# A change to a kernel

A Trainium2 kernel in raw Bass. Each change is traced through the code before it is run; then its result is given, and at the end why.

## The inputs

From the reference program:

~~~python
D_MODEL = 1024
BATCH = 1
SEQ = 256
DEPTH = 2
HEAD_DIM = 64
N_HEADS = D_MODEL // HEAD_DIM
D_FF = 4 * D_MODEL
DECAY_LORA = 64
AAA_LORA = 64
GATE_LORA = 160
N_SHIFT_MIX = 6
BLOCK_Q = 128
N_A_LAYERS = DEPTH // 2
N_B_LAYERS = DEPTH - N_A_LAYERS
NORM_EPS = 1e-6
GN_EPS = 64e-5
N_MIXERS = 2
NEG = -1e30
D_FF_2 = 4 * D_MODEL
RET_HEADS = 4
RET_DK = D_MODEL // RET_HEADS
RET_DV = 2 * RET_DK
RET_CHUNK = 128
RET_THETA = 10000.0
RET_IN = 2 * RET_HEADS * RET_DK + 2 * RET_HEADS * RET_DV
MOBA_HEADS = 8
MOBA_DH = D_MODEL // MOBA_HEADS
MOBA_BLOCK = 256
MOBA_TOPK = 3
MOBA_QCHUNK = 8
ROPE_THETA = 500000.0
ROPE_DIM = MOBA_DH // 4
MOBA_IN = 3 * MOBA_HEADS * MOBA_DH
_drawn_inputs = setup_inputs
def setup_inputs(seed=0):
    out = dict(first_inputs(seed))
    for name, value in second_inputs(seed + 1).items():
        if name != "x":
            out[name + "_2"] = value
    return out
def setup_inputs(seed=0):
    import zlib
    import numpy as np
    out = dict(_drawn_inputs(seed))
    spreads = {}
    factors = {'rwkv_w1': 8.0,
     'rwkv_w2': 8.0,
     'rwkv_a0': 2.977,
     'rwkv_a1': 3.052,
     'rwkv_a2': 3.171,
     'rwkv_k_k': 4.025,
     'rwkv_lnx_w': 2.787,
     'rwkv_lnx_b': 5.155,
     'kv_norm_g': 2.99,
     'k_norm_g': 5.84,
     'attn_norm_g': 5.918,
     'q_norm_g': 6.089,
     'ln_mlp_post_1_2': 2.787,
     'ln_mix_post_1_2': 2.904}
    for name, (base, spread) in spreads.items():
        noise = np.random.default_rng([zlib.crc32(name.encode()), seed]).standard_normal(out[name].shape)
        drawn = base * np.exp(spread * noise) if base else spread * noise
        out[name] = __import__('jax').numpy.asarray(drawn.astype(out[name].dtype))
    for name, factor in factors.items():
        out[name] = (out[name] * factor).astype(out[name].dtype)
    return out
~~~

## The kernel

This version passes the check below. Parts that the changes do not touch are left out, as marked.

~~~python
from contextlib import ExitStack
import numpy as np
import concourse.bass as bass
from concourse import mybir
F32 = mybir.dt.float32
F32R = mybir.dt.float32r
ACT = mybir.ActivationFunctionType
ALU = mybir.AluOpType
AXX = mybir.AxisListType.X
P = 128
D = 1024
T = 256
FF = 4096
MT = T // P
KT = D // P
RAW_RING, SPLIT_RING = 4, 2
UK, UN = 4, 512
NH = 16
HD = 64
# ... lines 20 to 37 left out
    for name, kt, nn in GEMMS:
# ... lines 39 to 50 left out
U0, CHUNK0, READ_COUNT, UNITS = plan()
# ... lines 52 to 55 left out
TURNS = [("rwkv", "rwkv_norm_g", 8, True, 0), ("rwo", None, 8, False, 0), ("mlp0", "mlp_norm_g0", 8, True, 0),
# ... lines 57 to 60 left out
TI = {t[0]: i for i, t in enumerate(TURNS)}
def turn_counts():
    turned, split, normed, b, s, n = [], [], [], 0, 0, 0
    for name, _, kt, norm, _ in TURNS:
# ... lines 65 to 71 left out
TURNED0, SPLIT0, NORM0 = turn_counts()
# ... lines 73 to 75 left out
FEEDS = ("rwo", "mlp0", "kv", "attn", "mlp1", "ret", "mlp2", "moba", "mlp3")
# ... lines 77 to 80 left out
def turn_slot(name, b):
    return (TURNS[TI[name]][4] * KT + 2 * b) % (2 * KT)
def constants():
    f = np.float32
    i = np.arange(P)
    c = {"ident": np.eye(P, dtype=f)}
# ... lines 87 to 121 left out
CONST_KEEP = ["ident", "pair_masks", "scan_masks", "head_window", "causal"]
def build(nc, a, out):
    with ExitStack() as ctx:
# ... lines 125 to 129 left out
        raw = sb("raw", [P, RAW_RING, UK, UN])
        whi = sb("whi", [P, SPLIT_RING, UK, UN], F32R)
        wlo = sb("wlo", [P, SPLIT_RING, UK, UN], F32R)
        XHL = sb("XHL", [P, 2 * KT, 2, T], F32R)
        XH, XL = XHL[:, :, 0], XHL[:, :, 1]
# ... lines 135 to 137 left out
        ident = keep["ident"]
# ... lines 139 to 143 left out
        arena = sb("arena", [P, NA])
        psum = [ctx.enter_context(nc.psum_tensor(f"bank{i}", [P, 512], F32)) for i in range(8)]
# ... lines 146 to 150 left out
            if len(dims) == 1:
                return v
            return v.rearrange(f"p ({' '.join(names)}) -> p {' '.join(names)}", **dict(zip(names, dims)))
        def gain(name, k):
            i = VECS.index(name)
# ... lines 156 to 161 stand in the diff
        post_ss = small[:, 8:12].rearrange("p (m n) -> p m n", m=2)
        post_ms, post_sd, post_rstd = small[:, 12:14], small[:, 14:16], small[:, 16:18]
        eps_col = small[:, 22:23]
        norm_v, norm_w = small[:, 24:26], small[:, 26:28]
        bonus = small[:, 32:64]
        key_rest = small[:, 120:128]
        state_scale = small[:, 160:184].rearrange("p (k j) -> p k j", j=3)
        gn_mean, gn_var = small[:, 72:80], small[:, 88:96]
        XN, JUNK = at(4096, MT, D), at(6144, 2, UN)
# ... lines 171 to 181 left out
        rT, kT, V, G = at(14592, KT, T), at(16640, KT, T), at(18688, MT, D), at(20736, MT, D)
# ... lines 183 to 191 left out
        Y = at(0, MT, D)
# ... lines 193 to 195 left out
        KEYS = [[at(10496 + 512 * (2 * i + e), UN) for e in range(2)] for i in range(2)]
        SR, SA = at(12544, UN), [at(13056, UN), at(23040, UN)]
        S0 = [at(9760, KT, HD), at(16128, KT, HD)]
        W = at(23808, D)
        KKSQ, KKR = at(14592, KT, T), at(20736, KT, T)
        SPREAD0 = at(14592, KT, P)
        BONUS = raw[:, 2].rearrange("p k (a t) -> p (k a) t", a=2)
        YQS = [raw[:, 2, 0], raw[:, 2, 0]] + [at(10496, UN)] * 2
# ... lines 204 to 209 stand in the diff
        SPREAD = at(23040, KT, P)
        fK, fKP, fV, fQ = at(0, KT, T), at(8240, NH, T), at(12336, MT, D), at(14384, KT, T)
        fSQ, negc, frn = at(16432, KT, T), at(18480, T), at(18736, T)
        fQ2 = [fQ, fSQ]
        wf, fz, fl = at(18992, KT, NH), at(19120, T), at(19376, T)
# ... lines 215 to 224 left out
        PTMP = at(22272, 2, MT, UN)
# ... lines 226 to 232 left out
        hi_done, lo_done, unit_used = sem("hi_done"), sem("lo_done"), sem("unit_used")
# ... lines 234 to 242 left out
        turned, turned_hi, turned_lo, hT_ready = sem("turned"), sem("turned_hi"), sem("turned_lo"), sem("hT_ready")
# ... lines 244 to 251 left out
        dve_step, pool_step = sem("dve_step"), sem("pool_step")
# ... lines 253 to 265 left out
        strict_half, strict_prod, rhs_prod, rhs_ready, sa_prod, sa_ready, y_prod, y_ready, keys_turned, keys_ready = (sem(n) for n in (
            "strict_half", "strict_prod", "rhs_prod", "rhs_ready", "sa_prod", "sa_ready", "y_prod", "y_ready",
# ... lines 268 to 272 left out
        y_centred, y_squared, gn_ms, gn_sd, y_done, gate_ready = (sem(n) for n in (
            "y_centred", "y_squared", "gn_ms", "gn_sd", "y_done", "gate_ready"))
# ... lines 275 to 285 left out
        def _(sp):
            def load_unit(name, u, row):
                if u >= RAW_RING:
                    sp.wait_ge(lo_done, 2 * (u - RAW_RING + 1))
                sp.dma_start(raw[:, u % RAW_RING].rearrange("p k n -> p (k n)"), a["w_" + name][row])\
                    .then_inc(raw_landed[u % RAW_RING], 16)
            for q in range(4):
                m, f = q % 2, q // 2
                sp.dma_start(X[:, m, f * UN:(f + 1) * UN], a["x"][:, m, f * UN:(f + 1) * UN]).then_inc(x_in[q], 16)
            sp.dma_start(vecs[:, :, :].rearrange("p v k -> p (v k)"), a["vecs"]).then_inc(vecs_in, 16)
            sp.dma_start(ident[:, :], a["ident"]).then_inc(ident_in, 16)
# ... lines 297 to 333 left out
        def _(act):
            done = [0]
            def hi_unit(u):
                act.wait_ge(raw_landed[u % RAW_RING], raw_full(u))
                for e in range(2):
                    ks = slice(e * UK // 2, (e + 1) * UK // 2)
                    if u >= SPLIT_RING:
                        act.wait_ge(unit_used, 2 * (u - SPLIT_RING) + e + 1)
                    act.activation(whi[:, u % SPLIT_RING, ks], raw[:, u % RAW_RING, ks], ACT.Copy).then_inc(hi_done, 1)
# ... lines 343 to 359 left out
            def norm_first():
# ... lines 361 to 367 left out
                for f in range(2):
                    s = slice(f * UN, (f + 1) * UN)
                    act.activation(XN[:, 1, s], X[:, 1, s], ACT.Copy, scale=norm_rstd[:, 1:2]).then_inc(xn_act, 1)
            def fetch(func, i=0):
                act.activation(small[:, i:i + 1], eps_col, func)
            def turn_hi(name, banks=None):
                i = TI[name]
                _, g, kt, _, half = TURNS[i]
                for b in banks or range(kt // 2):
                    act.wait_ge(turned, TURNED0[i] + b + 1)
                    if name == "attn":
                        act.wait_ge(turned_lo, SPLIT0[TI["kv"]] + b + 1)
                    src = bank_kt(turn_bank(name, b))
                    if g is None:
                        x = turn_slot(name, b)
                        act.activation(XH[:, x:x + 2], src, ACT.Copy).then_inc(turned_hi, 1)
                        continue
                    for j in range(2):
                        k = 2 * b + j
                        ins = act.activation(XH[:, half * KT + k], src[:, j], ACT.Copy, scale=gain(g, k))
                    ins.then_inc(turned_hi, 1)
            def read_chunk(name, n, put, ahead=False):
# ... lines 390 to 392 left out
                act.wait_ge(unit_used, 2 * (ue))
# ... lines 394 to 415 left out
            def mlp(i, after):
                b, name, t0 = U0[f"mlp{i}"], f"mlp{i}", 4 * MLP_STEPS * i
                def low_half(t):
                    if t % 4 < 3:
                        act.wait_ge(up_done, (t0 + t) // 4 * 3 + t % 4 + 1)
                    else:
                        act.wait_ge(unit_used, 2 * (b + (t - 3 if t > 3 else 2)))
                    if t0 + t >= 4:
                        act.wait_ge(up_sum, t0 + t - 3)
                    act.activation(UPL[:, t % 4], psum[up_bank(t)][:, T:2 * T], ACT.Copy).then_inc(up_low, 1)
                def hidden_hi(t):
                    act.wait_ge(square_done, t0 + t + 1)
                    act.activation(XH[:, KT + t % 8], HID[:, t % 4], ACT.Copy).then_inc(h_hi, 1)
# ... lines 429 to 450 left out
            def post_norm(i, u_of, bank0):
                order = squares_order(i)
                hi_upto(u_of(0) + 1)
                for q, (n, m) in enumerate(order):
# ... lines 455 to 459 left out
                    else:
                        act.wait_ge(unit_used, 2 * (u_of(n)))
# ... lines 462 to 487 left out
            def attention(a0, heads, L, E, PT, name):
                for h in range(1, heads + 1):
                    if h < heads:
                        head_exp(a0, h, L, E)
                    if h >= 1:
# ... lines 493 to 496 left out
                        act.activation(PT[:, g % 2], psum[2 + g % 2][:, 0:384], ACT.Copy).then_inc(pt_ready, 1)
# ... lines 498 to 501 left out
            def first_turned(b):
                act.wait_ge(turned, b + 1)
# ... lines 504 to 507 left out
            def first_to_hi(b):
                act.wait_ge(first_mixed, b + 1)
                act.activation(XH[:, 2 * b:2 * b + 2], XM[0][:, 2 * b:2 * b + 2], ACT.Copy).then_inc(first_hi, 1)
# ... lines 511 to 518 left out
            def mix_to_hi(order, half):
                act.wait_ge(mixed, order)
                act.activation(XH[:, half * KT:(half + 1) * KT], XM[order % 2], ACT.Copy).then_inc(mix_hi, 1)
# ... lines 522 to 553 left out
            act.activation(lwT, sT, ACT.Copy, scale=-float(np.exp(-0.5))).then_inc(lw_ready, 1)
# ... lines 555 to 574 left out
            for b in range(4):
                act.wait_ge(lora2, 8 + b + 1)
                act.activation(G[:, b // 2, (b % 2) * UN:(b % 2 + 1) * UN], psum[4 + b][:, :], ACT.Copy)\
# ... lines 578 to 581 left out
            def betas(c):
                for f in range(2):
                    act.wait_ge(first_masked, 2 * c + f + 1)
                    act.activation(MB[:, f], psum[4 + f][:, :].rearrange("p (h s) -> p h s", h=KT), ACT.Copy)\
                        .then_inc(beta_ready, 1)
            betas(0)
            def norm_square(r):
                act.wait_ge(y_centred, r + 1)
                act.activation(YQS[r], Y[:, r // 2, (r % 2) * UN:(r % 2 + 1) * UN], ACT.Square).then_inc(y_squared, 1)
            def norm_root(r):
                act.wait_ge(gn_ms, r + 1)
                act.activation(gn_var, gn_var, ACT.Sqrt).then_inc(gn_sd, 1)
            def group_norm(r):
                norm_square(r)
                norm_root(r)
            def right_side(j, g):
# ... lines 598 to 601 left out
                s = slice(g * T, (g + 1) * T)
                act.activation(SR[:, s], psum[4 + g][:, j % 2 * T:(j % 2 + 1) * T], ACT.Copy).then_inc(rhs_ready, 1)
            def solved(j, g):
                act.wait_ge(sa_prod, 2 * j + g + 1)
                s = slice(g * T, (g + 1) * T)
                act.activation(SA[j % 2][:, s], psum[SOLVED[g]][:, 0:T], ACT.Copy).then_inc(sa_ready, 1)
            def value_keys(c):
                act.wait_ge(keys_turned, 2 * c + 1)
                rows = half(0) if c else slice(0, P)
                for f in range(2):
                    act.activation(KEYS[0][f][rows], psum[f][rows, :], ACT.Copy).then_inc(keys_ready, 1)
            def rate_keys(c):
                act.wait_ge(keys_turned, 2 * c + 2)
                for blk in range(1 if c else 2):
                    act.activation(KEYS[1][blk], psum[2 + blk][:, :], ACT.Copy, scale=-1.0).then_inc(keys_ready, 1)
            def outputs(c, g):
                act.wait_ge(y_prod, c + 1)
                y = Y[:, c, g * UN:(g + 1) * UN].rearrange("p (k f d) -> p f k d", k=4, f=2)
# ... lines 620 to 625 stand in the diff
                else:
                    act.wait_ge(kappa_ready, 1)
                for i in range(5):
                    for f in range(2):
                        act.wait_ge(half_prod, 10 * c + 2 * i + f + 1)
                        act.activation(PM[:, f], psum[4 + f][:, :].rearrange("p (h s) -> p h s", h=KT), ACT.Copy)\
# ... lines 632 to 634 left out
                    if c == 0 and i == 4:
                        hi_upto(U0["rwo"] + 2)
                    if c and i == 1:
                        norm_square(0)
                    if c and i == 3:
                        norm_root(0)
                if c == 0:
                    act.wait_ge(bonus_sum, 1)
                    act.activation(rn, psum[7][:, 0:T], ACT.Copy).then_inc(bonus_copied, 1)
                right_side(2 * c, 0)
                value_keys(c)
                if c == 0:
                    act.wait_ge(bonus_turned, 1)
                    for q in range(2):
                        act.activation(
                            bonus[:, q * NH:(q + 1) * NH].rearrange("p (b j f) -> p j b f", b=2, j=4),
                            psum[7][:, T + q * P:T + (q + 1) * P].rearrange("p (j w) -> p j w", j=4)[:, :, 0:4]
# ... lines 652 to 674 stand in the diff
            turn_hi("mlp0", (2, 3))
            mlp(0, "kv")
            turn_hi("kv", (2, 3))
            hi_upto(U0["fk"] + 3)
            turn_hi("attn")
# ... lines 680 to 687 left out
            act.activation(WFH, wf.rearrange("p k n -> p (k n)"), ACT.Copy).then_inc(wf_hi, 1)
# ... lines 689 to 699 left out
            act.wait_ge(rstd_done, NORM0[TI["kv"]] + 1)
# ... lines 701 to 706 left out
            turn_hi("fo", (0, 1))
            hi_upto(U0["fo"] + 3)
            turn_hi("fo", (2, 3))
            hi_upto(U0["fo"] + 4 + 1)
            turn_hi("mlp1", (0, 1))
            hi_upto(U0["fo"] + 4 + 2)
            turn_hi("mlp1", (2, 3))
# ... lines 714 to 717 left out
            turn_hi("ret", (2, 3))
# ... lines 719 to 722 left out
            act.wait_ge(rstd_done, NORM0[TI["ret"]] + 1)
# ... lines 724 to 767 left out
            act.wait_ge(rstd_done, NORM0[TI["mlp2"]] + 1)
# ... lines 769 to 777 left out
            act.wait_ge(rstd_done, NORM0[TI["moba"]] + 1)
# ... lines 779 to 793 left out
            act.wait_ge(rstd_done, NORM0[TI["mlp3"]] + 1)
            post_norm(3, lambda n: U0["mlp3"] + MLP_UNITS - 1 + n, 2)
        @block.vector
        def _(dve):
            done = [0]
            steps = [0]
            def step(ins):
                steps[0] += 1
                ins.then_inc(dve_step, 1)
                dve.wait_ge(dve_step, steps[0])
            def lo_unit(u):
                for e in range(2):
                    ks = slice(e * UK // 2, (e + 1) * UK // 2)
                    dve.wait_ge(hi_done, 2 * u + e + 1)
                    dve.tensor_tensor(wlo[:, u % SPLIT_RING, ks], raw[:, u % RAW_RING, ks],
                                      whi[:, u % SPLIT_RING, ks].bitcast(F32), ALU.subtract).then_inc(lo_done, 1)
# ... lines 810 to 813 left out
            def stats(name):
# ... lines 815 to 825 left out
                elif name in ("mlp2", "mlp3"):
                    last = dve.scalar_tensor_tensor(norm_w, norm_v, NORM_EPS, norm_v, ALU.mult, ALU.mult)
# ... lines 828 to 834 left out
            def norm_first():
                dve.wait_ge(x_in[2], 16)
                step(dve.tensor_tensor(XN[:, 0, UN:D], X[:, 0, UN:D], X[:, 0, UN:D], ALU.mult))
                dve.tensor_reduce(norm_ss[:, 0, 1:2], XN[:, 0, UN:D], AXX, ALU.add).then_inc(ss_done, 1)
# ... lines 839 to 842 left out
            def turn_lo(name, banks=None):
                i = TI[name]
                _, g, kt, _, half = TURNS[i]
                for b in banks or range(kt // 2):
                    dve.wait_ge(turned_hi, SPLIT0[i] + b + 1)
                    src = bank_kt(turn_bank(name, b))
                    k = turn_slot(name, b)
                    if g is None:
                        dve.tensor_tensor(XL[:, k:k + 2], src, XH[:, k:k + 2].bitcast(F32), ALU.subtract)\
                            .then_inc(turned_lo, 1)
                        continue
                    for j in range(2):
                        ins = dve.scalar_tensor_tensor(XL[:, k + j], src[:, j], gain(g, 2 * b + j),
                                                       XH[:, k + j].bitcast(F32), ALU.mult, ALU.subtract)
                    ins.then_inc(turned_lo, 1)
            def residual_chunks(name, after):
                for n in range(2):
# ... lines 860 to 864 left out
                    dve.wait_ge(unit_used, 2 * (ue))
# ... lines 866 to 868 left out
            def mlp(i, after):
# ... lines 870 to 897 left out
                if after:
                    for n in range(2):
# ... lines 900 to 902 left out
                        dve.wait_ge(unit_used, 2 * (b + MLP_UNITS - 1 + n))
# ... lines 904 to 909 left out
            def post_norm(i, ue, bank0, row):
# ... lines 911 to 913 left out
                def gained(n, m):
                    if i in (1, 2) and n == 0 and m == 0:
                        dve.wait_ge(unit_used, 2 * (ue - 1))
# ... lines 917 to 1011 left out
            def mix_to_lo(j, order, half):
                dve.wait_ge(mix_hi, j)
                s = slice(half * KT, (half + 1) * KT)
                dve.tensor_tensor(XL[:, s], XM[order % 2], XH[:, s].bitcast(F32), ALU.subtract).then_inc(mix_lo, 1)
            def first_to_lo(b):
                dve.wait_ge(first_hi, b + 1)
                s = slice(2 * b, 2 * b + 2)
                dve.tensor_tensor(XL[:, s], XM[0][:, s], XH[:, s].bitcast(F32), ALU.subtract).then_inc(first_lo, 1)
# ... lines 1020 to 1094 left out
            step(dve.tensor_tensor(aT, kkT, aT, ALU.mult))
# ... lines 1096 to 1101 left out
            pm = keep["pair_masks"][:, :].unsqueeze(1).broadcast_to((P, 2, 3 * HD))
            def eight(i):
                return masks[:, i:i + 1].broadcast_to((P, KT, HD))
            def bank8(b):
                return psum[b][:, :].rearrange("p (h s) -> p h s", h=KT)
            def prepare(c):
# ... lines 1108 to 1110 left out
                for f in range(2):
                    dve.wait_ge(turn_prod, 2 * c + f + 1)
                    step(dve.tensor_tensor(TI_[:, f], bank8(6 + f), eight(0), ALU.mult))
# ... lines 1114 to 1117 left out
            def level(c, i, work):
                for f in range(2):
                    if i < 4:
                        n = 8 * c + 2 * i + f
                        dve.wait_ge(inv_prod, n + 1)
                        dve.tensor_tensor(TI_[:, f], TI_[:, f], bank8(6 + f), ALU.subtract).then_inc(inv_doubled, 1)
                        dve.wait_ge(inv_doubled, n + 1)
                        dve.transpose(TT_[:, f], TI_[:, f]).then_inc(doubled, 1)
                    else:
                        dve.wait_ge(step_prod, 2 * c + f + 1)
                        dve.tensor_tensor(TT_[:, f], TT_[:, f], bank8(6 + f), ALU.subtract).then_inc(doubled, 1)
# ... lines 1129 to 1135 left out
            def state(j):
                for g in range(2):
                    dve.wait_ge(state_prod, 2 * j + g + 1)
                    ps = slice(4 * g, 4 * g + 4)
                    dve.tensor_tensor(S0[(j + 1) % 2][:, ps],
                                      psum[STATE[g]][:, 0:T].rearrange("p (k d) -> p k d", k=4),
                                      state_scale[:, ps, j:j + 1].broadcast_to((P, 4, HD)), ALU.mult)\
                        .then_inc(state_ready, 1)
            def group_norm(r, part):
                y2 = Y[:, r // 2, (r % 2) * UN:(r % 2 + 1) * UN]
                y = y2.rearrange("p (h d) -> p h d", h=8)
                if part == 0:
                    dve.wait_ge(y_ready, 2 * r + 2)
                    step(dve.tensor_reduce(gn_mean, y, AXX, ALU.add))
                    step(dve.tensor_scalar(gn_mean, gn_mean, 1.0 / HD, None, ALU.mult))
                elif part == 1:
                    dve.tensor_tensor(y, y, gn_mean.unsqueeze(2).broadcast_to((P, 8, HD)), ALU.subtract)\
                        .then_inc(y_centred, 1)
                elif part == 2:
                    dve.wait_ge(y_squared, r + 1)
                    step(dve.tensor_reduce(gn_var, YQS[r].rearrange("p (h d) -> p h d", h=8), AXX, ALU.add))
                    dve.tensor_scalar(gn_var, gn_var, 1.0 / HD, GN_EPS, ALU.mult, ALU.add).then_inc(gn_ms, 1)
# ... lines 1158 to 1167 stand in the diff
                        .then_inc(y_done, 1)
            def first_work(i):
                for q in {0: (0,), 4: (1,)}.get(i, ()):
                    dve.wait_ge(acc_read["act"], READ_COUNT[CHUNK0["r"] + q][1])
                    s = slice(q * KT, (q + 1) * KT)
                    dve.tensor_tensor(by_chunks(AR[:, s, 1]), by_chunks(r16[:, s]), E1[:, s, :, 1:HD + 1], ALU.mult)\
                        .then_inc(rho_ready, 1)
                if i == 4:
                    dve.wait_ge(rho_ready, 2)
                    dve.wait_ge(kappa_ready, 1)
                    dve.wait_ge(lo_done, 2 * (U0["rwo"]))
# ... lines 1179 to 1183 left out
            def norm_work(i):
                if i:
                    pair_mask(1, i - 1)
                if i == 0:
                    group_norm(0, 0)
                    group_norm(0, 1)
                if i == 2:
                    group_norm(0, 2)
# ... lines 1192 to 1197 left out
            for q in range(4):
                pair_mask(0, q)
            state(0)
            lo_upto(U0["rwo"] + 1)
            state(1)
# ... lines 1203 to 1221 stand in the diff
            mlp(0, "kv")
            lo_upto(U0["fk"] + 3)
            turn_lo("attn")
            lo_upto(U0["fk"] + 5)
            stats("kv")
            lo_upto(U0["fq"] + 2)
            dve.wait_ge(wf_hi, 1)
            dve.tensor_tensor(WFL, wf.rearrange("p k n -> p (k n)"), WFH.bitcast(F32), ALU.subtract).then_inc(wf_lo, 1)
# ... lines 1230 to 1233 left out
            def normed_keys(b):
                dve.wait_ge(rn_spread, 4 + b + 1)
                for f in range(2):
                    s = slice(f * HD, (f + 1) * HD)
                    ins = dve.tensor_tensor(fKP[s, 2 * b + f:NH:8], bank_kt(4 + b)[s], fK[s, b:KT:4], ALU.mult)
                ins.then_inc(spread_read, 1)
            def normed_queries(f, b):
                dve.wait_ge(rn_spread, 8 + b + 1)
                s = slice(f * HD, (f + 1) * HD)
# ... lines 1243 to 1255 left out
            step(dve.tensor_copy(fc[0:NH, :], psum[5][0:NH, T:2 * T]))
            step(dve.tensor_tensor(fz[0:NH, :], psum[5][0:NH, 0:T], fc[0:NH, :], ALU.add))
            step(dve.tensor_tensor(fz[0:NH, :], psum[6][0:NH, 0:T], fz[0:NH, :], ALU.mult))
# ... lines 1259 to 1265 left out
            step(dve.scalar_tensor_tensor(fz[0:NH, :], fz[0:NH, :], 0.0, fl[0:NH, :], ALU.min, ALU.subtract))
            step(dve.memset(fl, 1.0))
            step(dve.tensor_tensor_scan(fc[0:NH, :], fl[0:NH, :], fz[0:NH, :], 0.0, ALU.mult, ALU.add))
# ... lines 1269 to 1278 left out
            turn_lo("mlp1", (2, 3))
# ... lines 1280 to 1285 left out
            step(dve.tensor_tensor(rSIN, psum[6][:, 0:T], rSIN, ALU.mult))
            cos2 = rCOS.unsqueeze(1).broadcast_to((P, 2, T))
            sin2 = rSIN.unsqueeze(1).broadcast_to((P, 2, T))
            for i, (name, dst) in enumerate((("rq", rQ), ("rk", rK))):
                for n in range(2):
# ... lines 1291 to 1293 left out
                    dve.wait_ge(unit_used, 2 * (ue))
# ... lines 1295 to 1364 left out
            def read_scaled(name, dst, n):
                g, ue = CHUNK0[name] + n, U0[name] + 2 * (n + 1)
                lo_upto(ue + 1)
                dve.wait_ge(unit_used, 2 * (ue))
# ... lines 1369 to 1401 left out
        def _(pool):
# ... lines 1403 to 1419 left out
            def gate(r):
# ... lines 1421 to 1428 left out
                pool.tensor_tensor(w.rearrange("p (h d) -> p h d", h=8), v.rearrange("p (h d) -> p h d", h=8),
                                   bs.unsqueeze(2).broadcast_to((P, 8, HD)), ALU.mult).then_inc(pool_step, 1)
# ... lines 1431 to 1438 left out
            pool.wait_ge(lo_done, 2 * (U0["rwo"]))
# ... lines 1440 to 1478 left out
        def _(pe):
            def turn(name, src, banks=None):
                i = TI[name]
                kt = TURNS[i][2]
                for b in banks or range(kt // 2):
                    if name == "reo" and b in (2, 3):
                        pe.wait_ge(turned_lo, SPLIT0[i] + b - 1)
                    if name == "reo" and b in (6, 7):
                        pe.wait_ge(turned_lo, SPLIT0[i] + b - 3)
                    for j in range(2):
                        for m in range(MT):
                            k = 2 * b + j
                            ins = pe.transpose(psum[turn_bank(name, b)][:, j * T + m * P:j * T + (m + 1) * P],
                                               src[:, m, k * P:(k + 1) * P], ident[:, :])
                    ins.then_inc(turned, 1)
# ... lines 1494 to 1498 left out
            def feed(name, f):
                pe.wait_ge(residual, RESIDUALS[name] - 2 * (1 - f))
                turn(name, X, (2 * f, 2 * f + 1))
            def feed_by_rows(name):
                for m in range(MT):
                    if m == 0:
                        pe.wait_ge(residual, RESIDUALS[name] - 2)
                    for b in range(2):
# ... lines 1507 to 1514 left out
                        if m:
                            ins.then_inc(turned, 1)
# ... lines 1517 to 1522 left out
            def passes(out_, x, w, xs, ws, start, stop_=False):
                (xh, xl), (wh, wl) = x, w
                pe.matmul(out_, xh[xs], wh[ws], start=start, stop=False)
                pe.matmul(out_, xh[xs], wl[ws], start=False, stop=False)
                return pe.matmul(out_, xl[xs], wh[ws], start=False, stop=stop_)
# ... lines 1528 to 1537 left out
            def parts_of(name):
                return (lambda b: pe.wait_ge(turned_hi, SPLIT0[TI[name]] + b + 1),
                        lambda b: pe.wait_ge(turned_lo, SPLIT0[TI[name]] + b + 1))
            def chunk(name, n, form, half=0, kts=KT, ready=None, by_rows=False, mids=(), parts=None):
# ... lines 1542 to 1545 left out
                for kg in range(kts // UK):
# ... lines 1547 to 1551 left out
                    for k in range(UK):
# ... lines 1553 to 1560 left out
                        if parts:
                            if k % 2 == 0:
                                pe.wait_ge(lo_done, 2 * u + k // 2 + 1)
                                pair_by_parts(parts, kt // 2, [
# ... lines 1565 to 1567 left out
                                    for e in range(2) for f in range(UK)]).then_inc(unit_used, 1)
                            continue
                        if k % 2 == 0:
                            pe.wait_ge(lo_done, 2 * u + k // 2 + 1)
                        first, last = kt == 0, kt == kts - 1
# ... lines 1573 to 1584 left out
                        if k % 2:
                            ins.then_inc(unit_used, 1)
                    if by_rows and kg == kts // UK - 1:
                        pe.wait_ge(lo_done, 2 * u + 2)
                        for m in range(MT):
# ... lines 1590 to 1594 left out
                            ins.then_inc(unit_used if m else half_done, 2 if m else 1)
            def split_ready(name, fed=True):
                def ready(b):
                    if b == 1 and not fed:
                        feed(name, 1)
                    pe.wait_ge(turned_lo, SPLIT0[TI[name]] + b + 1)
                return ready
            def mlp(i, after):
                b, name, t0 = U0[f"mlp{i}"], f"mlp{i}", 4 * MLP_STEPS * i
                def up(u, j, kg):
                    for k2 in range(0, UK, 2):
                        kt = kg * UK + k2
                        pe.wait_ge(lo_done, 2 * u + k2 // 2 + 1)
                        if j == 0 and kt == 0 and i >= 2:
                            pe.wait_ge(turned_hi, SPLIT0[TI[name]] + 1)
# ... lines 1610 to 1615 left out
                            pe.wait_ge(turned_lo, SPLIT0[TI[name]] + 1)
# ... lines 1617 to 1622 left out
                            ins.then_inc(unit_used, 1)
                            continue
                        if j == 0:
                            pe.wait_ge(turned_lo, SPLIT0[TI[name]] + kt // 2 + 1)
                        for f in range(UK):
# ... lines 1628 to 1640 left out
                            if f == UK - 1:
                                ins.then_inc(unit_used, 1)
                            elif kt + 2 == KT:
                                ins.then_inc(up_done, 1)
                def down(u, n, j):
# ... lines 1646 to 1649 left out
                    for q in range(UK * MT):
                        k, m = (q % UK, q // UK) if by_rows else (q // MT, q % MT)
                        if m == 0 and k % 2 == 0:
                            pe.wait_ge(lo_done, 2 * u + k // 2 + 1)
# ... lines 1654 to 1660 left out
                        if not by_rows and m and k % 2:
                            ins.then_inc(unit_used, 1)
                    if by_rows:
                        ins.then_inc(unit_used, 2)
# ... lines 1665 to 1673 left out
            def head_sums(i, sq):
# ... lines 1675 to 1679 left out
                if i:
                    pe.wait_ge(rstd_done, NORM0[TI["kv"]] + 1)
# ... lines 1682 to 1821 left out
            def r_tiles():
                g = CHUNK0["r"] + 1
                pe.wait_ge(acc_read["act"], READ_COUNT[g - 2][1])
                for kt in range(KT):
                    u, k = U0["r"] + 2 + kt // UK, kt % UK
                    pe.wait_ge(lo_done, 2 * u + k // 2 + 1)
# ... lines 1828 to 1832 left out
                    if k % 2:
                        ins.then_inc(unit_used, 1)
# ... lines 1835 to 1846 left out
            def pair_products(c, q):
# ... lines 1848 to 1850 left out
                elif c and q == 0:
                    pe.wait_ge(y_ready, 4)
# ... lines 1853 to 1871 left out
            def part(blk, p):
# ... lines 1873 to 1875 left out
            def strict_values(c, g, f):
# ... lines 1877 to 1880 left out
                for p in range(4 * g, 4 * g + 4):
                    for blk in range(2):
                        ins = pe.matmul(psum[4 + g][half(blk ^ f), part(blk, p)], M[f][half(blk), p, 0:HD],
# ... lines 1884 to 1886 left out
            def carried_rates(j, g):
# ... lines 1888 to 1890 left out
                for p, f in heads_of(g):
                    ins = pe.matmul(psum[4 + g][half(blk ^ f), part(blk, p)], AR[half(f), 2 * p + c, 0, half(blk)],
                                    S0[j % 2][half(f), p], start=False, stop=(p == KT - 1), skip_group_check=True)
                ins.then_inc(rhs_prod, 1)
            def carried_state(j):
                for g in range(2):
                    for p, f in heads_of(g):
                        ins = pe.matmul(psum[STATE[g]][half(f), part(0, p)], ident[half(f), half(f)], S0[j % 2][half(f), p],
# ... lines 1899 to 1907 left out
            def token_keys(c, of_rates):
# ... lines 1909 to 1912 left out
                for p in range(KT):
                    for blk in range(1 if c else 2):
                        for f in range(2):
                            o = psum[2 + blk][half(blk ^ f), col(p)] if of_rates else psum[f][half(blk), col(p)]
                            src = BE if of_rates else kT
                            ins = pe.matmul(o, src[half(f), p, c * P + blk * HD:c * P + (blk + 1) * HD],
                                            ident[half(f), half(f)], start=(p == 0), stop=(p == KT - 1))
                ins.then_inc(keys_turned, 1)
            def solve(j, g):
                blk = j % 2
                pe.wait_ge(rhs_ready, 2 * j + g + 1)
                for p, f in heads_of(g):
                    o = half(blk ^ f)
                    ins = pe.matmul(psum[SOLVED[g]][o, part(0, p)], TT_[o, f, p], SR[o, col(p)], start=(p % 4 == 0),
                                    stop=(p % 4 == 3))
                ins.then_inc(sa_prod, 1)
            def state_from_values(j):
                c, blk = j // 2, j % 2
                for p in range(KT):
                    for f in range(2):
                        ins = pe.matmul(psum[STATE[p // 4]][half(f), part(0, p)], KEYS[0][f][half(blk), col(p)],
# ... lines 1934 to 1942 left out
            def state_from_solved(j, g):
                blk = j % 2
                pe.wait_ge(sa_ready, 2 * j + g + 1)
                for p, f in heads_of(g):
                    o = half(blk ^ f)
                    ins = pe.matmul(psum[STATE[g]][half(f), part(0, p)], KEYS[1][blk][o, col(p)], SA[blk][o, col(p)],
                                    start=False, stop=(p % 4 == 3), skip_group_check=True)
                ins.then_inc(state_prod, 1)
            def outputs_from_solved(j, g):
                blk = j % 2
                pe.wait_ge(sa_ready, 2 * j + g + 1)
                for p, f in heads_of(g):
                    o = half(blk ^ f)
# ... lines 1956 to 1961 stand in the diff
                    carried_rates(j, 0)
                    carried_rates(j, 1)
                if j:
                    if j < 3:
# ... lines 1966 to 1971 stand in the diff
                if j % 2 == 0:
                    pe.wait_ge(keys_ready, 7 if c else 4)
                solve(j, 1)
                if j < 3:
                    pe.wait_ge(keys_ready, 6 if c else 2)
                    if j:
# ... lines 1978 to 1992 left out
            for c in range(2):
# ... lines 1994 to 2040 left out
                if c == 0:
                    pe.wait_ge(bonus_copied, 1)
                    for q in range(2):
                        ins = pe.transpose(psum[7][:, T + q * P:T + (q + 1) * P], rn[:, q * P:(q + 1) * P], ident[:, :])
# ... lines 2045 to 2049 left out
                strict_values(c, 1, 1)
                if c:
                    carried_rates(2, 1)
                if c == 0:
                    pe.wait_ge(bonus_read, 2)
                else:
# ... lines 2056 to 2063 stand in the diff
                        g, u = CHUNK0[name] + n, U0[name] + 2 * kg + n
                        if kg == 0:
                            pe.wait_ge(acc_read["act"], READ_COUNT[g - 2][1])
                        by_rows = after is None and kg == 1 and n == 1
                        if kg == 0 and n == 0:
                            for b in range(2):
                                pe.wait_ge(lo_done, 2 * u + b + 1)
                                pe.wait_ge(turned_hi, SPLIT0[TI[name]] + b + 1)
                                for k in (2 * b, 2 * b + 1):
                                    for m in range(MT):
                                        o, x = psum[(g % 2) * 2 + m][:, :], XH[:, k, m * P:(m + 1) * P]
                                        pe.matmul(o, x, whi[:, u % SPLIT_RING, k], start=(k == 0), stop=False)
                                        pe.matmul(o, x, wlo[:, u % SPLIT_RING, k], start=False, stop=False)
                                pe.wait_ge(turned_lo, SPLIT0[TI[name]] + b + 1)
                                for k in (2 * b, 2 * b + 1):
                                    for m in range(MT):
                                        ins = pe.matmul(psum[(g % 2) * 2 + m][:, :], XL[:, k, m * P:(m + 1) * P],
                                                        whi[:, u % SPLIT_RING, k], start=False, stop=False)
                                ins.then_inc(unit_used, 1)
                            continue
                        for q in range(UK * MT):
                            k, m = (q % UK, q // UK) if by_rows else (q // MT, q % MT)
                            kt = kg * UK + k
                            if m == 0 and k % 2 == 0:
                                pe.wait_ge(lo_done, 2 * u + k // 2 + 1)
                            if n == 0 and m == 0 and k % 2 == 0:
                                ready(kt // 2)
                            if n == 1 and kt == 1 and m == 0:
                                ahead()
                            if n == 1 and kt == 7 and m == 0 and after:
                                feed(after, 0)
                            ins = passes(psum[(g % 2) * 2 + m][:, :], (XH, XL), (whi, wlo),
                                         (slice(None), kt, slice(m * P, (m + 1) * P)), (slice(None), u % SPLIT_RING, k),
                                         kt == 0, kt == KT - 1)
                            if by_rows and q == UK - 1:
                                ins.then_inc(half_done, 1)
                            if not by_rows and m and k % 2:
# ... lines 2101 to 2110 stand in the diff
            chunk("fq", 0, "feature", 1, ready=lambda b: pe.wait_ge(turned_lo, SPLIT0[TI["fo"]]),
                  mids=((4, lambda: head_sums(1, fSQ)),))
            chunk("fq", 1, "feature", 1, mids=((2, lambda: head_spread(1, frn)),))
            def query_sums_and_forget():
                pe.wait_ge(spread_read, 8)
                head_sums(2, fSQ)
                pe.wait_ge(fox_in, 16 * 3)
                pe.wait_ge(wf_lo, 1)
                for k in range(KT):
                    cols = slice(k * NH, (k + 1) * NH)
                    pe.matmul(psum[5][0:NH, :], WFH[:, cols], XHL[:, k].rearrange("p h t -> p (h t)"), start=(k == 0),
                              stop=False)
                    pe.matmul(psum[5][0:NH, 0:T], WFL[:, cols], XH[:, k], start=False, stop=(k == KT - 1))
# ... lines 2124 to 2140 left out
            both_columns("fo", split_ready("fo"), att_last(0, "fo", fO), "mlp1")
            mlp(1, "ret")
            def ret_row():
                pe.wait_ge(rstd_done, NORM0[TI["ret"]] + 1)
                spread_row(norm_rstd, 6, 0, P).then_inc(row_ready, 1)
            chunk("rq", 0, "feature", ready=split_ready("ret", False), mids=((6, ret_row),))
# ... lines 2147 to 2179 left out
            def first_head():
                pe.wait_ge(ret_out, 6)
                turn("reo", rG, (0, 1))
# ... lines 2183 to 2186 left out
            def reo_ready(b):
                if b == 0:
                    turn("reo", rG, (2, 3))
# ... lines 2190 to 2194 left out
                pe.wait_ge(turned_lo, SPLIT0[TI["reo"]] + b + 1)
# ... lines 2196 to 2211 left out
            def moba_row():
                pe.wait_ge(rstd_done, NORM0[TI["moba"]] + 1)
# ... lines 2214 to 2289 left out
~~~

## The check

Each version is built for the chip and then run in the instruction-level simulator with its race detector on. The run must end, and the outputs must be finite and agree with the reference within bounds. A version can fail by a data race, a semaphore race, a deadlock, NaN or inf, wrong values, a read of memory that it has not written, or a refusal by the build. The simulator fills memory that was never written with NaN and refuses most reads of bytes that still belong to an earlier tile.

## Change 1, to the kernel above

~~~diff
--- before.py
+++ after.py
@@ -156,6 +156,10 @@
             return vecs[:, i, k:k + 1]
         def bank_kt(b):
             return psum[b][:, :].rearrange("p (a t) -> p a t", a=2)
+        def bank4(b):
+            return psum[OUTPUT_BANK[b]][:, :].rearrange("p (k t) -> p k t", k=4)
+        def by_output(x, b):
+            return x[:, b % 2 * 4:b % 2 * 4 + 4, b // 2 * P:(b // 2 + 1) * P]
         norm_ss = small[:, 18:22].rearrange("p (m n) -> p m n", m=2)
         norm_ms, norm_rstd = small[:, 2:4], small[:, 4:6]
         norm_sd = small[:, 6:8]
@@ -204,6 +208,7 @@
         LNROW = raw[:, 3].rearrange("p (i k) n -> p i (k n)", i=2)
         GATE_ORDER = (2, 3, 0, 1)
         SOLVED, STATE = (6, 2), (7, 3)
+        OUTPUT_BANK = (3, 7, 4, 5)
         def half(o):
             return slice(o * HD, (o + 1) * HD)
         ones, mids = at(24064, P), small[:, 128:160].rearrange("p (q b) -> p q b", b=2)
@@ -620,6 +625,9 @@
                 for f in range(2):
                     act.activation(y[:, f], psum[f][:, g * T:(g + 1) * T].rearrange("p (k d) -> p k d", k=4), ACT.Copy)\
                         .then_inc(y_ready, 1)
+            def output_hi(b):
+                act.wait_ge(turned, TURNED0[TI["rwo"]] + b + 1)
+                act.activation(by_output(XH, b), bank4(b), ACT.Copy).then_inc(turned_hi, 1)
             for c in range(2):
                 if c:
                     betas(1)
@@ -652,23 +660,25 @@
                             .rearrange("p j (b f) -> p j b f", b=2), ACT.Copy).then_inc(bonus_read, 1)
                 right_side(2 * c, 1)
                 rate_keys(c)
+                if c:
+                    norm_square(1)
+                    norm_root(1)
                 solved(2 * c, 0)
                 solved(2 * c, 1)
-                if c:
-                    norm_square(1)
                 right_side(2 * c + 1, 0)
                 right_side(2 * c + 1, 1)
-                if c:
-                    norm_root(1)
                 solved(2 * c + 1, 0)
                 solved(2 * c + 1, 1)
+                if c:
+                    output_hi(0)
+                    output_hi(1)
                 outputs(c, 0)
                 outputs(c, 1)
             group_norm(2)
-            turn_hi("rwo", (0, 1))
+            output_hi(2)
             group_norm(3)
             hi_upto(U0["rwo"] + 3)
-            turn_hi("rwo", (2, 3))
+            output_hi(3)
             hi_upto(U0["rwo"] + 4 + 1)
             turn_hi("mlp0", (0, 1))
             hi_upto(U0["rwo"] + 4 + 2)
@@ -1158,10 +1168,15 @@
                 elif part == 3:
                     dve.wait_ge(gn_sd, r + 1)
                     step(dve.reciprocal(gn_var, gn_var))
-                    step(dve.tensor_tensor(y, y, gn_var.unsqueeze(2).broadcast_to((P, 8, HD)), ALU.mult))
+                    x = y if r < 2 else G[:, r // 2, (r % 2) * UN:(r % 2 + 1) * UN].rearrange("p (h d) -> p h d", h=8)
+                    step(dve.tensor_tensor(y, x, gn_var.unsqueeze(2).broadcast_to((P, 8, HD)), ALU.mult))
                 elif part == 4:
                     dve.wait_ge(gate_ready, GATE_ORDER.index(r) + 1)
-                    step(dve.tensor_tensor(y2, y2, G[:, r // 2, (r % 2) * UN:(r % 2 + 1) * UN], ALU.mult))
+                    gr = G[:, r // 2, (r % 2) * UN:(r % 2 + 1) * UN]
+                    if r < 2:
+                        step(dve.tensor_tensor(y2, y2, gr, ALU.mult))
+                    else:
+                        dve.tensor_tensor(gr, y2, gr, ALU.mult)
                 else:
                     v = W[:, (r % 2) * UN:(r % 2 + 1) * UN] if r >= 2 else V[:, 0, r * UN:(r + 1) * UN]
                     dve.tensor_tensor(y2, y2, v, ALU.add)\
@@ -1203,19 +1218,27 @@
             prepare(1)
             for i in range(5):
                 level(1, i, norm_work)
-            state(2)
+            def output_lo(b):
+                dve.wait_ge(turned_hi, SPLIT0[TI["rwo"]] + b + 1)
+                dve.tensor_tensor(by_output(XL, b), bank4(b), by_output(XH, b).bitcast(F32), ALU.subtract)\
+                    .then_inc(turned_lo, 1)
+            group_norm(1, 0)
+            group_norm(1, 1)
             for part in range(3, 6):
                 group_norm(0, part)
-            for part in range(6):
+            for part in range(2, 6):
                 group_norm(1, part)
+            state(2)
             lo_upto(U0["rwo"] + 2)
-            for part in range(6):
+            output_lo(0)
+            output_lo(1)
+            for part in (0, 1, 4, 2, 3, 5):
                 group_norm(2, part)
-            turn_lo("rwo", (0, 1))
-            for part in range(6):
+            output_lo(2)
+            for part in (0, 1, 4, 2, 3, 5):
                 group_norm(3, part)
             lo_upto(U0["rwo"] + 3)
-            turn_lo("rwo", (2, 3))
+            output_lo(3)
             residual_chunks("rwo", "mlp0")
             lo_upto(U0["mlp0"] + 2)
             turn_lo("mlp0", (2, 3))
@@ -1956,6 +1979,27 @@
                     ins = pe.matmul(psum[f][half(blk), col(p)], M[f][o, p, 2 * HD:3 * HD], SA[blk][o, col(p)], start=False,
                                     stop=(p == KT - 1), skip_group_check=True)
                 return ins
+            def turn_output(b):
+                m = b // 2
+                for k in range(4):
+                    kt = b % 2 * 4 + k
+                    ins = pe.transpose(psum[OUTPUT_BANK[b]][:, k * P:(k + 1) * P], Y[:, m, kt * P:(kt + 1) * P],
+                                       ident[:, :])
+                ins.then_inc(turned, 1)
+            def output_product(m, n, ks, first=None):
+                for k in ks:
+                    u = U0["rwo"] + 2 * (k // UK) + n
+                    if k % 2 == 0:
+                        pe.wait_ge(lo_done, 2 * u + k % UK // 2 + 1)
+                    if k % 4 == 0:
+                        pe.wait_ge(turned_lo, SPLIT0[TI["rwo"]] + 2 * m + k // 4 + 1)
+                    if first and k == ks[0] + 1:
+                        first()
+                    ins = passes(psum[2 * n + m][:, :], (XH, XL), (whi, wlo),
+                                 (slice(None), k, slice(m * P, (m + 1) * P)),
+                                 (slice(None), u % SPLIT_RING, k % UK), k == 0, k == KT - 1)
+                    if m and k % 2:
+                        ins.then_inc(unit_used, 1)
             def chunk_step(j):
                 c = j // 2
                 if j % 2:
@@ -1966,6 +2010,10 @@
                         carried_state(j)
                     pe.wait_ge(keys_ready, 6 if c else 2)
                     carried_outputs(j)
+                if j == 3:
+                    pe.wait_ge(y_done, 2)
+                    turn_output(0)
+                    turn_output(1)
                 if j % 2 == 0:
                     pe.wait_ge(doubled, 10 * c + 10)
                 solve(j, 0)
@@ -2056,8 +2104,22 @@
                     pe.wait_ge(doubled, 20)
                 chunk_step(2 * c)
                 chunk_step(2 * c + 1)
+            output_product(0, 1, range(4))
+            pe.wait_ge(y_ready, 8)
+            output_product(0, 0, range(4))
             pe.wait_ge(y_done, 3)
-            turn("rwo", Y, (0, 1))
+            turn_output(2)
+            output_product(1, 0, range(4))
+            output_product(1, 1, range(4))
+            def output_last():
+                pe.wait_ge(y_done, 4)
+                turn_output(3)
+            output_product(0, 0, range(4, 8), output_last)
+            output_product(1, 0, range(4, 8))
+            output_product(0, 1, range(4, 8))
+            output_product(1, 1, range(4, 6))
+            feed("mlp0", 0)
+            output_product(1, 1, range(6, 8))
             def both_columns(name, ready, ahead, after=None):
                 for kg in range(2):
                     for n in range(2):
@@ -2101,10 +2163,6 @@
                                 ins.then_inc(unit_used, 1)
                         if by_rows:
                             ins.then_inc(unit_used, 2)
-            def rwo_last():
-                pe.wait_ge(y_done, 4)
-                turn("rwo", Y, (2, 3))
-            both_columns("rwo", split_ready("rwo"), rwo_last, "mlp0")
             mlp(0, "kv")
             chunk("fk", 0, "feature", ready=split_ready("kv", False))
             chunk("fk", 1, "feature")
~~~

### Trace

1. The hunks, in order.
- `bank4`, `by_output`: views of bank `OUTPUT_BANK[b]` as 4×128, and of XH/XL as 4 k-tiles by one 128-token half.
- `OUTPUT_BANK = (3, 7, 4, 5)`.
- `output_hi(b)`: ACT, bank to XH, `turned` to `turned_hi`.
- ACT loop: `norm_square(1)` and `norm_root(1)` move ahead of `solved(2,·)`. `output_hi(0)` and `(1)` come before `outputs(1,·)`; 2 and 3 come later.
- `group_norm` parts 3 and 4: for r>=2 the gate product goes into G, unstepped, and part 3 reads G.
- DVE: `output_lo`; groups 0 and 1 go before `state(2)`; groups 2 and 3 run parts (0,1,4,2,3,5).
- PE: `turn_output`, `output_product`, the j==3 turn, the unrolled rwo product, and removal of `both_columns("rwo", ...)` and `rwo_last`.

2. Views. For b=3, `by_output` gives k-tiles 4..7 and tokens 128..255. `turn_output(3)` reads Y[:,1,kt*128...] for kt 4..7 into bank 5 columns k*128. The layouts match. Four units per operand are counted in `turned`, `turned_hi` and `turned_lo`, the same number as the former four rwo turns, so SPLIT0 and TURNED0 keep their meaning. Transpose output is fp32 in PSUM, and the ACT and DVE reads are legal.

3. Do banks 3 and 7 still hold live data at j=3? They are STATE banks. `state(2)` reads them and increments `state_ready`; the state update runs only under `j < 3`, so nothing writes them as state later. `carried_rates(3, ·)` reads S0[1], which `state(2)` writes, and its call stands before the turn. Its wait is among the left-out lines. For c=1, `rate_keys` covers only blk 0 (bank 2), so bank 3 is not a key bank.

4. Is there a cycle around the early group 1? DVE after level(1,4): group 1 part 0 needs `y_ready` 4, given by `outputs(0,·)`. Part 1 raises `y_centred` to 2. Group 0 part 3 needs `gn_sd` 1, given by ACT at c=1, i=3. Group 1 part 2 needs `y_squared` 2, given by ACT after `rate_keys(1)`, and ACT's root needs `gn_ms` 2 from that same part. Then `state(2)` follows. ACT's `rate_keys(1)` depends on PE key turns, whose waits are partly left out; no printed line makes them depend on `state(2)`. Gates 0 and 1 need `gate_ready` 3 and 4, whose Pool waits are left out. No cycle shows.

5. YQS[0] and YQS[1] share raw[:,2,0]. The r=0 reduce precedes part 1 of r=1 on DVE and is stepped, so ACT's second square follows it. Shared `gn_var` is rewritten for r=1 only after the stepped part 3 of r=0.

6. Rwo product, first trip: `output_product(0, 1, range(4))` writes bank 2, the old SOLVED[1]. Its last reader is ACT `solved(3,1)`, covered by `wait_ge(sa_ready, 2 * j + g + 1)` = 8. Bank 0 is written after `y_ready` 8, as bank 1 is, so `outputs` has finished reading both. Bank 3 is written by product (1,1), after `turned_lo` base+3, which follows `output_lo(0)`. `turn_output(2)` reuses bank 4 after `y_done` 3.

7. Units. `(1,0,0..3)` releases U0, `(1,1,0..3)` U0+1, `(1,0,4..7)` U0+2, and `(1,1,4..7)` U0+3: the consumption order is kept. The k=4 wait on unit U0+2 precedes `output_last` at k=5. ACT `hi_upto(+3)` and DVE `lo_upto(+3)` need only U0 used and group 3 done, not turn 3. `feed("mlp0", 0)` needs the first residual chunk, reached when U0+2 is used, which precedes it. The semaphore chain runs to its end.

8. Now groups 2 and 3 on DVE, where the reordered parts change which waits stand between neighbours. Part 1 is `dve.tensor_tensor(y, y, gn_mean..., ALU.subtract).then_inc(y_centred, 1)`: it writes Y[:,1,0:512] for r=2 and is not wrapped in `step`. Previously part 2 followed, with `dve.wait_ge(y_squared, r + 1)`; ACT raises that only after `y_centred`, so the write was complete before DVE touched y again. The new next instruction is part 4: `dve.wait_ge(gate_ready, GATE_ORDER.index(r) + 1)`, then `dve.tensor_tensor(gr, y2, gr, ALU.mult)`, reading the same 512 columns.

9. Could the `gate_ready` wait order it? For r=2 the value is 1 and for r=3 it is 2. Printed gate code works on v, bs and w, not Y. By `GATE_ORDER`, gates 2 and 3 precede gates 0 and 1. Group 0's part 4 already waited for count 3 and group 1's for 4, before `y_ready` 6 was even awaited. So counts 1 and 2 were met before the subtract issued, and the wait cannot order it, whatever the omitted lines hold.

10. Does DVE queue order suffice? The Trainium skill's Vector page states that the pipeline drain does not make a same-engine read-after-write safe: with no semaphore between two consecutive ops the reader sees the tail stale. The kernel follows that rule elsewhere: `level` waits on `inv_doubled` before transposing TI_, and `step` waits on its own increment. Between part 1 and part 4 nothing waits on `y_centred` or `dve_step`. The access is unordered for r=2 and again for r=3.

11. Is the unstepped write of gr a second fault? Part 3 reads G after part 2's stepped `tensor_reduce` and the stepped reciprocal, both later on the in-order queue, plus `gn_sd`. An intervening completed op covers it. Part 3's write of y follows ACT's square read through `y_squared`. Both close.

12. Forecast: the first fault met is the DVE read of `y2` in part 4 at r=2, unordered with part 1's write. It is present on every schedule. Hidden lines could only add faults. What stays uncertain is whether the detector counts an adjacent same-engine pair; the kernel's own `step` discipline suggests it does. If it does not, the rest of the trace points to a pass.

Verdict before the run: it fails with a data race (chance of passing: 27 in 100).

### Result

The version failed with a data race.

~~~text
RaceCondition: Single-core race (core 0)
READ(arena) without proper synchronization with prior op WRITE(arena) which is DVE instruction #242, but this READ is only synchronized with DVE instructions through #241.
Prior Instruction I-3411 : DVE TensorTensor wait:S[dve_step]>=27 out=[dt.float32@arena_set+1024:[[24832, 128], [1, 512]]] in=[dt.float32@arena_set+1024:[[24832, 128], [1, 512]], dt.float32@small_set+72:[[192, 128], [1, 8], [0, 64]]] op=AluOpType.subtract  update:S[y_centred]++1
Current Instruction I-3413 : DVE TensorTensor wait:S[gate_ready]>=1 out=[dt.float32@arena_set+21760:[[24832, 128], [1, 512]]] in=[dt.float32@arena_set+1024:[[24832, 128], [1, 512]], dt.float32@arena_set+21760:[[24832, 128], [1, 512]]] op=AluOpType.mult 
~~~

## Trying a fix

Steps 8 to 10 found this fault. I-3411 is part 1's subtract at r=2, DVE #242, raising `y_centred`; I-3413 is part 4 reading the same 512 columns at arena 1024, covered only through #241. A wait on `y_centred` at `r + 1` there also covers r=3.

~~~diff
--- before.py
+++ after.py
@@ -1177,4 +1177,5 @@
                         step(dve.tensor_tensor(y2, y2, gr, ALU.mult))
                     else:
+                        dve.wait_ge(y_centred, r + 1)
                         dve.tensor_tensor(gr, y2, gr, ALU.mult)
                 else:
~~~

Part 1 raises `y_centred` once per group, in the order 0, 1, 2, 3, so counts 3 and 4 mean that the subtract of r=2 or r=3 has completed. No count changes, and the producer stands earlier on the same queue, so no cycle arises. The unstepped write of `gr` is covered by part 2's later step. The remaining risk lies in the interleaved output turns and products, which this race may have hidden behind left-out lines. Chance of passing: 83 in 100.

The patched version passed the check.

The run confirms that the wait on `y_centred` orders both pairs, r=2 and r=3, and that no fault lay hidden behind the first; it was made in the simulator, not on a chip. The patch cures the fault with only the order needed. The same wait could stand right after part 1's subtract.

## Why change 1 failed

The rule is on the Trainium skill's Vector page: the drain makes no same-engine read-after-write safe, and consecutive ops without a semaphore were measured reading stale data. Those reads took a one-column statistic or went straight to the tail of the written tile; this read starts at the first column, and whether a chip would return stale data for it is not run. Before the change, part 2's `y_squared` wait, through ACT, protected these lines.

The trace in hindsight. The forecast was right, and steps 8 to 10 decided it. The counts hold: `GATE_ORDER` gives waits of 3 and 4 for groups 0 and 1, then 1 and 2 for groups 2 and 3, and part 0 of r=2 waits for `y_ready` 6. The result settles step 12's doubt whether the detector counts an adjacent same-engine pair. Steps 3, 4 and 7 rested partly on left-out lines: the waits of `carried_rates` and `token_keys`, the Pool gate waits, and the bodies behind `hi_upto` and `residual_chunks`; the patched version ran through them without a fault. Step 11 closed the unstepped write of `gr`, and the patched version leaves that write unstepped and passes.

To carry over. When parts of a DVE sequence are reordered, check for each unstepped write which later wait used to cover it, even one that went round through ACT. Then check that the new next reader still has such a wait.
